# Transformer block with gated linear attention, sparse attention and gated feed-forward

A Trainium2 kernel in Tile, and a series of changes to it. Each change is traced through the code, then its result is given.

The kernel normalises 256 tokens, projects them through w_in, runs gated linear attention and three-branch sparse attention, adds the w_out product to the residual and finishes with a gated FFN of 11 blocks of 512 columns. In most products TensorE multiplies operands that ScalarE and VectorE split into a rounded hi part and a lo remainder, summing three products per weight slice into one of eight PSUM banks. The main generators are advanced by drive, which calls side() to resume small generators waiting in urgent and later, so Python resumption order fixes the code order of every instruction. Tiles come from tagged pools with fixed slot counts, and the framework derives semaphores from reads and writes of those tiles. Before the FFN, ffn_pools releases cp, sp and wp and opens new pools in their place; in the pairs of PAIRS7 gate and up products share seven multiplications instead of eight.

## The inputs

The reference program's inputs, by name, type and shape:

~~~text
x: float32 [1, 256, 2048]
attn_norm_g: float32 [1, 2048]
w_in: float32 [1, 2048, 5672]
gla_conv_w: float32 [1, 4, 2048]
gla_gate_w2: float32 [1, 16, 512]
gla_gate_b: float32 [1, 512]
gla_norm_g: float32 [1, 256]
nsa_q_norm_g: float32 [1, 128]
nsa_kc_norm_g: float32 [1, 128]
nsa_ks_norm_g: float32 [1, 128]
nsa_kw_norm_g: float32 [1, 128]
cmp_k_pos: float32 [1, 32, 128]
cmp_k_w1: float32 [1, 4096, 128]
cmp_k_w2: float32 [1, 128, 128]
cmp_v_pos: float32 [1, 32, 128]
cmp_v_w1: float32 [1, 4096, 128]
cmp_v_w2: float32 [1, 128, 128]
w_out: float32 [1, 2048, 2048]
ffn_norm_g: float32 [1, 2048]
w_gate: float32 [1, 2048, 5632]
w_up: float32 [1, 2048, 5632]
w_down: float32 [1, 5632, 2048]
~~~

## The kernel

This version passes the check below.

~~~python
from contextlib import ExitStack, nullcontext
import concourse.bass as bass
import concourse.tile as tile
from concourse import mybir
from concourse._compat import with_exitstack
from concourse.masks import make_identity
F32 = mybir.dt.float32
F32R = mybir.dt.float32r
BF16 = mybir.dt.bfloat16
AF = mybir.ActivationFunctionType
ALU = mybir.AluOpType
AX = mybir.AxisListType
P = 128
S = 256
NT = S // P
D = 2048
KT = D // P
DFF = 5632
FB = 512
NFB = DFF // FB
EPS = 1e-6
NEG = -1e30
ISQ = 128.0 ** -0.5
NCMP = 15
TAU = 16.0
WARM = (3, 2, 1)
LEVELS = (0, 1, 2, 4, 8, 16, 32, 64)
NLEV = len(LEVELS)
C_LR, C_GO, C_NQ, C_KC, C_KS, C_KW, C_NG = 2048, 2064, 3088, 4112, 4624, 5136, 5648
@with_exitstack
def kernel_body(
    ctx: ExitStack, tc: tile.TileContext, x, attn_norm_g, w_in, conv_w, gate_w2, gate_b, gla_norm_g,
    q_g, kc_g, ks_g, kw_g, k_pos, k_w1, k_w2, v_pos, v_w1, v_w2, w_out, ffn_norm_g, w_gate, w_up, w_down,
    out,
):
    nc = tc.nc
    act, mm = nc.scalar.activation, nc.tensor.matmul
    TT, TS, STT = nc.vector.tensor_tensor, nc.vector.tensor_scalar, nc.vector.scalar_tensor_tensor
    kp = ctx.enter_context(tc.tile_pool(name="kp", bufs=1))
    gp = ctx.enter_context(tc.tile_pool(name="gp", bufs=1))
    pp = ctx.enter_context(tc.tile_pool(name="pp", bufs=8, space=bass.MemoryType.PSUM))
    wp = tc.alloc_tile_pool(name="wp", bufs=2)
    sp = tc.alloc_tile_pool(name="sp", bufs=1)
    cp = tc.alloc_tile_pool(name="cp", bufs=1)
    n_tiles = [0]
    def slot(pool, tag, bufs):
        def f(shape, dt=F32):
            n_tiles[0] += 1
            return pool.tile([P] + list(shape), dt, tag=tag, bufs=bufs, name=f"{tag}_{n_tiles[0]}")
        return f
    g4, g2, g1, small = slot(gp, "g4", 24), slot(sp, "g2", 13), slot(sp, "g1", 7), slot(sp, "sm", 12)
    def bank():
        n_tiles[0] += 1
        return pp.tile([P, 512], F32, tag="bank", name=f"bank_{n_tiles[0]}")
    def behind(op):
        return tc.issue_after(op.ins) if op is not None else nullcontext()
    def f32(t):
        return t.bitcast(F32)
    urgent, later = [], []
    def side():
        for queue in (urgent, later):
            while queue:
                try:
                    next(queue[0])
                    return
                except StopIteration:
                    queue.pop(0)
    def drain(queue):
        while queue:
            for _ in queue.pop(0):
                pass
    def drive(mains, pace):
        credit = 0.0
        for m in mains:
            for units in m:
                credit += units
                while credit >= pace:
                    side()
                    credit -= pace
    last = {}
    def weight(tag, nk, w, bufs, dt=F32R):
        n_tiles[0] += 1
        t = wp.tile([P, (4 if tag == "raw" else 2) * 536], dt, tag=tag, bufs=bufs, name=f"{tag}_{n_tiles[0]}")
        return t[:, :nk * w].rearrange("p (k w) -> p k w", w=w)
    def load(src, nk, w):
        r = weight("raw", nk, w, 3, F32)
        last["dma"] = nc.sync.dma_start(r, src)
        return r
    def split(r, nk, w, k0=0, fine=False):
        res = []
        for k in range(k0, nk, 2):
            h, o = weight("hi", 2, w, 4), weight("lo", 2, w, 4)
            for i, n in ((0, 1), (1, 1)) if fine else ((0, 2),):
                act(h[:, i:i + n], r[:, k + i:k + i + n], AF.Copy)
                TT(o[:, i:i + n], r[:, k + i:k + i + n], f32(h[:, i:i + n]), ALU.subtract)
            res += [(h[:, 0], o[:, 0]), (h[:, 1], o[:, 1])]
        return res
    def fetch(mat, k0, nk, c0, w):
        return load(mat[k0 * P:(k0 + nk) * P, c0:c0 + w].rearrange("(k p) w -> p k w", p=P), nk, w)
    xv = x.rearrange("(t p) d -> p t d", p=P)
    NQ = 4
    def load_x(q):
        xt = g4([NT, 512])
        nc.sync.dma_start(xt, xv[:, :, q * 512:(q + 1) * 512])
        return xt
    def small_loads():
        nc.sync.dma_start(rows[0:16, :], ffn_norm_g.rearrange("o (c p) -> (o c) p", p=P))
        for i, a in enumerate((q_g, kc_g, ks_g, kw_g)):
            nc.sync.dma_start(rows[16 + i:17 + i, :], a)
        nc.sync.dma_start(rows2[0:64, :], conv_w.rearrange("o i (c p) -> (o i c) p", p=P))
        nc.sync.dma_start(rows2[64:96, :], k_pos[0])
        nc.sync.dma_start(rows2[96:128, :], v_pos[0])
        nc.sync.dma_start(w2b[0:16, :], gate_w2[0])
        nc.sync.dma_start(w2b[16:17, :], gate_b)
        nc.sync.dma_start(gng, gla_norm_g.to_broadcast([P, 256]))
        nc.sync.dma_start(cw2[:, 0, :], k_w2[0])
        nc.sync.dma_start(cw2[:, 1, :], v_w2[0])
    wi = w_in[0]
    W0 = 528
    rows0, rows, rows2 = g1([P]), g1([P]), g1([P])
    w2b = cp.tile([17, 512], F32, name="w2b")
    gng = cp.tile([P, 256], F32, name="gng")
    cw2 = cp.tile([P, 2, P], F32, name="cw2")
    nc.sync.dma_start(rows0[0:16, :], attn_norm_g.rearrange("o (c p) -> (o c) p", p=P))
    x_sb, first = [g4([NT, 512])], [weight("raw", 4, W0, 3, F32)]
    for c in range(2):
        k = slice(2 * c, 2 * c + 2)
        nc.sync.dma_start(x_sb[0][:, :, c * 256:(c + 1) * 256], xv[:, :, c * 256:(c + 1) * 256])
        nc.sync.dma_start(first[0][:, k], wi[2 * c * P:(2 * c + 2) * P, C_LR:C_LR + W0].rearrange("(k p) w -> p k w", p=P))
    x_sb.append(load_x(1))
    first.append(fetch(wi, 4, 4, C_LR, W0))
    x_sb += [load_x(2), load_x(3)]
    warm = g1([2, P])
    nc.vector.memset(warm, 0.0)
    act(g1([P]), warm[:, 0, :], AF.Silu)
    wb = bank()
    def warm_up(n):
        for _ in range(n):
            mm(wb[:, :256], warm[:, 0, :], warm, start=True, stop=True)
    warm_up(WARM[0])
    ident = kp.tile([P, P], F32, name="ident")
    make_identity(nc, ident)
    mhalf = kp.tile([P, 16], F32, name="mhalf")
    nc.gpsimd.memset(mhalf, -0.5)
    def transpose(o, i, n=P):
        return nc.tensor.transpose(o, i, ident[:n, :n])
    def rsqrt_(o, i):
        nc.gpsimd.tensor_tensor(o, i, mhalf[:i.shape[0], :i.shape[1]], ALU.pow)
    cols = kp.tile([P, 164], F32, name="cols")
    pc = bank()
    have_rows = transpose(pc[:, 0:16], rows0[:16, :], 16)
    have_cols = nc.vector.tensor_copy(cols[:, 0:16], pc[:, 0:16])
    ag, fg, gains = cols[:, 0:16], cols[:, 16:32], cols[:, 32:36]
    cw = cols[:, 36:100].rearrange("p (i c) -> p i c", i=4)
    pos = cols[:, 100:164].rearrange("p (w j) -> p w j", w=2)
    kgain = cp.tile([P, 3], F32, name="kgain")
    def cols_rest():
        for _ in range(8):
            yield
        with behind(last["dma"]):
            small_loads()
        for _ in range(20):
            yield
        pc = bank()
        transpose(pc[:, 0:P], rows2)
        transpose(pc[:, P:P + 20], rows[:20, :], 20)
        nc.vector.tensor_copy(cols[:, 36:164], pc[:, 0:P])
        nc.vector.tensor_copy(cols[:, 16:36], pc[:, P:P + 20])
        TS(kgain, gains[:, 1:4], gains[:, 0:1], None, ALU.mult)
    def flip(src, q, gcol, hi, lo):
        for pair in range(2):
            p = bank()
            for j in range(2):
                k = 2 * pair + j
                for t in range(NT):
                    last["t"] = transpose(p[:, j * S + t * P:j * S + (t + 1) * P], src[:, t, k * P:(k + 1) * P])
                yield
            for part in range(2):
                for j in range(2):
                    k = 2 * pair + j
                    g, v = gcol[:, 4 * q + k:4 * q + k + 1], p[:, j * S:(j + 1) * S]
                    if part == 0:
                        last["a"] = act(hi[:, k, :], v, AF.Copy, scale=g)
                    else:
                        STT(lo[:, k, :], v, g, f32(hi[:, k, :]), ALU.mult, ALU.subtract)
    def squares(src, q, ss):
        for t in range(NT):
            junk = g2([512])
            act(junk, src[:, t, :], AF.Square, accum_out=ss[:, t, q:q + 1])
    def rms(out, ss):
        ms = small([NT])
        nc.vector.tensor_reduce(ms, ss, AX.X, ALU.add)
        TS(ms, ms, 1.0 / D, EPS, ALU.mult, ALU.add)
        rsqrt_(out, ms)
    def chunk(banks, xh, xl, ws, first_, end, parts=((0, 512),), t_first=False):
        order = [(k, t) for k in range(4) for t in range(NT)]
        if t_first:
            order.sort(key=lambda kt: kt[1])
        for k, t in order:
            wh, wl = ws[k]
            for i, (a, m) in enumerate(((xh, wh), (xh, wl), (xl, wh))):
                for (off, w), bk in zip(parts, banks):
                    last["mm"] = mm(
                        bk[t], a[:, k, t * P:(t + 1) * P], m[:, off:off + w],
                        start=(first_ and k == 0 and i == 0), stop=(end and k == 3 and i == 2))
                yield 2
    n_h, n_l = [], []
    def proj(c0, evac, parts=((0, 512),), start=None):
        w = parts[-1][0] + parts[-1][1]
        banks = [[bank()[:, :pw] for _ in range(NT)] for _, pw in parts]
        ws = start(0) if start else None
        for q in range(NQ):
            if not start:
                ws = split(fetch(wi, 4 * q, 4, c0, w), 4, w)
            for i, u in enumerate(chunk(banks, n_h[q], n_l[q], ws, q == 0, q == 3, parts)):
                yield u
                if start and i == 6 and q < 3:
                    with behind(last["mm"] if q == 0 else None):
                        nxt = start(q + 1)
            if start and q < 3:
                ws = nxt
        evac(banks)
    ssx = cp.tile([P, NT, NQ], F32, name="ssx")
    rx = cp.tile([P, NT], F32, name="rx")
    rx2 = cp.tile([P, NT], F32, name="rx2")
    def first_chunk(q):
        hi, lo = g4([4, S], F32R), g4([4, S], F32R)
        n_h.append(hi)
        n_l.append(lo)
        r = first[q] if q < 2 else fetch(wi, 4 * q, 4, C_LR, W0)
        turn = flip(x_sb[q], q, ag, hi, lo)
        next(turn)
        next(turn)
        if q == 0:
            with behind(last["t"]):
                warm_up(WARM[1])
        next(turn)
        with behind(have_cols if q == 0 else None), behind(last["a"]):
            res = split(r, 2, W0, fine=q == 0)
        for _ in turn:
            pass
        if q == 0:
            with behind(last["t"]):
                warm_up(WARM[2])
        with behind(last["a"]):
            res += split(r, 4, W0, 2)
            squares(x_sb[q], q, ssx)
        if q == 3:
            rms(rx, ssx)
            TT(rx2, rx, rx, ALU.mult)
            urgent.append(cols_rest())
        return res
    lrT = cp.tile([17, S], F32, name="lrT")
    nc.gpsimd.memset(lrT, 1.0)
    gout = [g4([NT, 512]) for _ in range(2)]
    def ev_go(b):
        def f(banks):
            if b == 0:
                lr = small([NT, 16])
                for t in range(NT):
                    TS(lr[:, t, :], banks[0][t][:, 0:16], rx[:, t:t + 1], None, ALU.mult)
            for t in range(NT):
                at = 0
                for bk in banks:
                    src = bk[t][:, 16:] if b == 0 and at == 0 else bk[t]
                    n = src.shape[1]
                    act(gout[b][:, t, at:at + n], src, AF.Silu, scale=rx[:, t:t + 1])
                    at += n
            if b == 0:
                later.append(gla_gate(lr))
        return f
    lmask = cp.tile([P, NLEV, P], F32, name="lmask")
    cneg = cp.tile([P, 2, P], BF16, name="cneg")
    identb = cp.tile([P, P], BF16, name="identb")
    mneg = cp.tile([P, NT, NCMP], F32, name="mneg")
    mone = cp.tile([P, NT, NCMP], F32, name="mone")
    def affine(ap, pattern, base, cm, fill=0.0):
        nc.gpsimd.affine_select(
            out=ap, in_=ap, pattern=pattern, compare_op=ALU.is_ge, fill=fill, base=base, channel_multiplier=cm)
    def constants():
        nc.gpsimd.memset(lmask, ISQ)
        for li, l in enumerate(LEVELS):
            if l == 0:
                affine(lmask[:, li, :], [[-1, P]], 0, 1)
                affine(lmask[:, li, :], [[1, P]], 0, -1)
                continue
            nb = P // (2 * l)
            v = lmask[:, li, :].rearrange("p (b h i) -> p b h i", h=2, i=l)
            nc.gpsimd.memset(v[:, :, 0, :], 0.0)
            affine(v[:, :, 1, :], [[-2 * l, nb], [0, l]], 0, 1)
            affine(v[:, :, 1, :], [[2 * l, nb], [0, l]], l - 1, -1)
        cnegf = g1([2, P])
        nc.gpsimd.memset(cnegf, 0.0)
        affine(cnegf, [[0, 2], [-1, P]], 0, 1, NEG)
        nc.vector.tensor_copy(cneg, cnegf)
        nc.vector.tensor_copy(identb, ident)
        nc.gpsimd.memset(mneg, 0.0)
        affine(mneg, [[P, NT], [-16, NCMP]], -31, 1, NEG)
        nc.gpsimd.memset(mone, 1.0)
        affine(mone, [[P, NT], [-16, NCMP]], -31, 1, 0.0)
    dec = {}
    def gla_gate(lr):
        dec["f"], dec["r"] = g4([4, S]), g4([4, S])
        nc.gpsimd.memset(dec["r"], 0.0)
        for _ in range(20):
            yield
        p = bank()
        for t in range(NT):
            transpose(p[:16, t * P:(t + 1) * P], lr[:, t, :])
        nc.vector.tensor_copy(lrT[:16, :], p[:16, :S])
        for _ in range(24):
            yield
        z, pz = dec["f"], []
        for i in range(2):
            pz.append(bank())
            for h in range(2):
                c = (2 * i + h) * P
                mm(pz[i][:, h * S:(h + 1) * S], w2b[:, c:c + P], lrT, start=True, stop=True)
                yield
        for i in range(2):
            act(z[:, 2 * i:2 * i + 2, :], pz[i], AF.Abs)
        yield
        act(z, z, AF.Exp, scale=-1.0)
        for _ in range(4):
            yield
        act(z, z, AF.Ln, bias=1.0)
        for i in range(2):
            zi = z[:, 2 * i:2 * i + 2, :]
            STT(zi, pz[i].rearrange("p (h s) -> p h s", h=2), 0.0, zi, ALU.min, ALU.subtract)
        yield
    qT, kT = g4([4, S]), g4([4, S])
    v_sb = [g4([1024]) for _ in range(NT)]
    def turn_pair(src, pair):
        p = bank()
        for j in range(2):
            for t in range(NT):
                c = (2 * pair + j) * P
                transpose(p[:, j * S + t * P:j * S + (t + 1) * P], src[:, t, c:c + P])
            yield
        return p.rearrange("p (j s) -> p j s", j=2)
    def scaled(banks):
        u = g4([NT, 512])
        for t in range(NT):
            act(u[:, t, :], banks[0][t], AF.Copy, scale=rx[:, t:t + 1])
        return u
    def conv(u, ct, dst):
        for _ in range(8):
            yield
        for pair in range(2):
            ps = yield from turn_pair(u, pair)
            y = g2([2, S])
            for c in range(2):
                ch = ct + 2 * pair + c
                TS(y[:, c, :], ps[:, c, :], cw[:, 3, ch:ch + 1], None, ALU.mult)
                for i in range(1, 4):
                    STT(y[:, c, i:], ps[:, c, :S - i], cw[:, 3 - i, ch:ch + 1], y[:, c, i:], ALU.mult, ALU.add)
            yield from dst(pair, y)
    def ev_conv(ct, dst):
        def f(banks):
            urgent.append(conv(scaled(banks), ct, dst))
        return f
    def to_qk(dst):
        def f(pair, y):
            act(dst[:, 2 * pair:2 * pair + 2, :], y, AF.Silu)
            yield
        return f
    def to_v(b):
        def f(pair, y):
            act(y, y, AF.Silu)
            c0 = (4 * b + 2 * pair) * P
            for _ in range(10):
                yield
            p = bank()
            for t in range(NT):
                for c in range(2):
                    transpose(p[:, t * S + c * P:t * S + (c + 1) * P], y[:, c, t * P:(t + 1) * P])
                yield
            for t in range(NT):
                nc.scalar.copy(v_sb[t][:, c0:c0 + 2 * P], p[:, t * S:(t + 1) * S])
        return f
    m_h, m_l = {}, {}
    def gla_decay(hp):
        e = dec[hp] = {}
        hs = slice(2 * hp, 2 * hp + 2)
        def cut(a, l):
            return a.rearrange("p h (n r i) -> p (h n) r i", r=2, i=l)
        f_, r_, q_, k_ = (a[:, hs, :] for a in (dec["f"], dec["r"], qT, kT))
        for l in LEVELS[1:]:
            e[l] = g2([2, S])
            f, r, q, k, ev = (cut(a, l) for a in (f_, r_, q_, k_, e[l]))
            n = f.shape[1]
            act(ev[:, :, 1, :], f[:, :, 1, :], AF.Exp, scale=1.0 / TAU)
            if l > 1:
                act(ev[:, :, 0, :], r[:, :, 0, :], AF.Exp, scale=1.0 / TAU)
            yield
            yield
            TT(r[:, :, 0, :], r[:, :, 0, :], f[:, :, 1, l - 1:l].to_broadcast([P, n, l]), ALU.add)
            TT(f[:, :, 1, :], f[:, :, 1, :], f[:, :, 0, l - 1:l].to_broadcast([P, n, l]), ALU.add)
            if l > 1:
                TT(ev[:, :, 0, :], ev[:, :, 0, :], k[:, :, 0, :], ALU.mult)
            else:
                nc.vector.tensor_copy(ev[:, :, 0, :], k[:, :, 0, :])
            TT(ev[:, :, 1, :], ev[:, :, 1, :], q[:, :, 1, :], ALU.mult)
            yield
            yield
        off = e["off"] = g2([2, S])
        for b, (a, m) in enumerate(((r_, k_), (f_, q_))):
            tb = slice(b * P, (b + 1) * P)
            act(off[:, :, tb], a[:, :, tb], AF.Exp, scale=1.0 / TAU)
            TT(off[:, :, tb], off[:, :, tb], m[:, :, tb], ALU.mult)
        yield
    def gla_scores(h, b, res):
        tb = slice(b * P, (b + 1) * P)
        m, e = g4([NLEV, P]), dec[h // 2]
        for half in range(2):
            p = bank()
            for j in range(4):
                l = LEVELS[4 * half + j]
                u, w = (e[l][:, h % 2, tb],) * 2 if l else (kT[:, h, tb], qT[:, h, tb])
                mm(p[:, j * P:(j + 1) * P], u, w, start=True, stop=True)
                yield
            TT(m[:, 4 * half:4 * half + 4, :], p.rearrange("p (l t) -> p l t", l=4),
               lmask[:, 4 * half:4 * half + 4, :], ALU.mult)
        sc = g1([P])
        nc.vector.tensor_reduce(sc, m.rearrange("p l t -> p t l"), AX.X, ALU.add)
        res["s"] = sc
    def gla_out(h, r0, r1):
        pof = bank()
        off = dec[h // 2]["off"][:, h % 2, :]
        mm(pof[:, 0:P], off[:, 0:P], off[:, P:], start=True, stop=True)
        yield
        sof = g1([P])
        act(sof, pof[:, 0:P], AF.Copy, scale=ISQ)
        ve = slice(h * 256, (h + 1) * 256)
        po = bank()
        mm(po[:, 0:256], r0["s"], v_sb[0][:, ve], start=True, stop=True)
        yield
        mm(po[:, 256:512], r1["s"], v_sb[1][:, ve], start=True, stop=False)
        yield
        mm(po[:, 256:512], sof, v_sb[0][:, ve], start=False, stop=True)
        yield
        ss = small([NT])
        for t in range(NT):
            junk = g1([256])
            act(junk, po[:, t * 256:(t + 1) * 256], AF.Square, accum_out=ss[:, t:t + 1])
        ro = small([NT])
        TS(ro, ss, 1.0 / 256, EPS, ALU.mult, ALU.add)
        rsqrt_(ro, ro)
        y = g2([NT, 256])
        gv = slice((h % 2) * 256, (h % 2 + 1) * 256)
        for t in range(NT):
            STT(y[:, t, :], po[:, t * 256:(t + 1) * 256], ro[:, t:t + 1], gng, ALU.mult, ALU.mult)
            TT(y[:, t, :], y[:, t, :], gout[h // 2][:, t, gv], ALU.mult)
        urgent.append(gla_turn(h, y))
    def gla_turn(h, y):
        for _ in range(20):
            yield
        if h % 2 == 0:
            m_h[h // 2], m_l[h // 2] = g4([4, S], F32R), g4([4, S], F32R)
        p = bank()
        for j in range(2):
            for t in range(NT):
                transpose(p[:, j * S + t * P:j * S + (t + 1) * P], y[:, t, j * P:(j + 1) * P])
            yield
        put_mix(h // 2, slice(2 * (h % 2), 2 * (h % 2) + 2), slice(0, S), p.rearrange("p (j s) -> p j s", j=2))
    def in_parts(hi, lo, ps):
        act(hi, ps, AF.Copy)
        TT(lo, ps, f32(hi), ALU.subtract)
    def put_mix(i, js, ts, ps):
        in_parts(m_h[i][:, js, ts], m_l[i][:, js, ts], ps)
    def gla_mix():
        units = [(h, b) for h in range(4) for b in range(NT)]
        res = {u: {} for u in units}
        yield from gla_decay(0)
        nxt = iter(())
        for i, (h, b) in enumerate(units):
            if i == 1:
                nxt = gla_decay(1)
            if i == 4:
                yield from nxt
            for _ in gla_scores(h, b, res[h, b]):
                yield
                next(nxt, None)
            if b == 0 and h > 0:
                yield from gla_out(h - 1, res[h - 1, 0], res[h - 1, 1])
        for _ in range(7):
            yield
        yield from gla_out(3, res[3, 0], res[3, 1])
    st = {}
    def ev_kc(banks):
        urgent.append(turn_kc(scaled(banks)))
    def turn_kc(u):
        for _ in range(8):
            yield
        st["uT"] = g4([2, 2, S])
        for pair in range(2):
            ps = yield from turn_pair(u, pair)
            nc.scalar.copy(st["uT"][:, pair], ps)
        later.insert(1 if later else 0, compress())
    def ev_kv(br):
        def f(banks):
            if br == 0:
                for name, shape in (("kh", [2, 2, S]), ("kl", [2, 2, S]), ("vh", [2, NT, S]), ("vl", [2, NT, S])):
                    st[name] = g4(shape, F32R)
            if br == 1:
                gate = st["gate"] = cp.tile([P, NT, 24], F32, name="gate")
            for t in range(NT):
                pv = banks[1][t][:, :S]
                vh = st["vh"][:, br, t, :]
                act(vh, pv, AF.Copy, scale=rx[:, t:t + 1])
                STT(st["vl"][:, br, t, :], pv, rx[:, t:t + 1], f32(vh), ALU.mult, ALU.subtract)
                key_norm(br, t, banks[0][t])
                if br == 1:
                    gt = small([24])
                    TS(gt, banks[1][t][:, S:], rx[:, t:t + 1], -1.0, ALU.mult, ALU.mult)
                    TS(gt, gt, 80.0, None, ALU.min)
                    act(gt, gt, AF.Exp)
                    TS(gt, gt, 1.0, None, ALU.add)
                    nc.vector.reciprocal(gate[:, t, :], gt)
        return f
    def key_norm(br, t, ps):
        ss = small([2])
        for h in range(2):
            junk = g1([P])
            act(junk, ps[:, h * P:(h + 1) * P], AF.Square, accum_out=ss[:, h:h + 1])
        rk = small([2])
        TS(rk, ss, rx2[:, t:t + 1], 1.0 / 128, ALU.mult, ALU.mult)
        TS(rk, rk, EPS, None, ALU.add)
        rsqrt_(rk, rk)
        TS(rk, rk, rx[:, t:t + 1], None, ALU.mult)
        kk = g1([2, P])
        for h in range(2):
            TS(kk[:, h, :], ps[:, h * P:(h + 1) * P], rk[:, h:h + 1], None, ALU.mult)
        urgent.append(key_turn(br, t, kk))
    def key_turn(br, t, kk):
        for _ in range(12):
            yield
        p = bank()
        for h in range(2):
            transpose(p[:, h * P:(h + 1) * P], kk[:, h, :])
        yield
        g, pv = kgain[:, 1 + br:2 + br], p[:, :S].rearrange("p (h s) -> p h s", h=2)
        kh, kl = (st[name][:, br, :, t * P:(t + 1) * P] for name in ("kh", "kl"))
        act(kh, pv, AF.Copy, scale=g)
        STT(kl, pv, g, f32(kh), ALU.mult, ALU.subtract)
    kcm = cp.tile([P, 2 * NCMP], F32, name="kcm")
    vcm = [cp.tile([NCMP, 2, P], F32R, name=f"vcm{i}") for i in range(2)]
    N2 = 2 * NCMP
    def compress():
        uT = st["uT"]
        for w, w1 in enumerate((k_w1, v_w1)):
            ph = bank()
            nc.vector.memset(ph[:, :P], 0.0)
            for half in range(2):
                j0 = 16 * half
                r = load(w1[0, half * 2048:(half + 1) * 2048, :].rearrange("(j p) h -> p j h", p=P), 16, P)
                blk = g2([16, 2, NCMP])
                for h in range(2):
                    u = uT[:, w, h, j0:j0 + 240].rearrange("p (n j) -> p j n", j=16)
                    TT(blk[:, :, h, :], u, pos[:, w, j0:j0 + 16].unsqueeze(2).to_broadcast([P, 16, NCMP]), ALU.add)
                for _ in range(9):
                    yield
                for j in range(16):
                    g = 32 * (j % 4)
                    mm(ph[g:g + N2, :P], blk[:, j].rearrange("p h n -> p (h n)"), r[:, j, :], start=(half == 0 and j < 4),
                       stop=(half == 1 and j >= 12), tile_position=(0, g), skip_group_check=True)
                    if j % 16 == 15:
                        yield
            hs = g1([P])
            nc.vector.tensor_copy(hs, ph[:, :P])
            for _ in range(6):
                yield
            pt = bank()
            transpose(pt[:, :P], hs)
            hid = g1([32])
            nc.vector.tensor_reduce(hid, pt[:, :P].rearrange("p (g m) -> p m g", g=4), AX.X, ALU.add)
            act(hid, hid, AF.Silu)
            for _ in range(5):
                yield
            pk = bank()
            if w == 0:
                mm(pk[:N2, :P], hid[:, :N2], cw2[:, 0, :], start=True, stop=True)
                ss = small([1])
                junk = g1([P])
                act(junk[:N2], pk[:N2, :P], AF.Square, accum_out=ss[:N2])
                TS(ss[:N2], ss[:N2], 1.0 / 128, EPS, ALU.mult, ALU.add)
                rk = small([1])
                rsqrt_(rk[:N2], ss[:N2])
                kk = g1([P])
                TS(kk[:N2], pk[:N2, :P], rk[:N2], None, ALU.mult)
                for _ in range(25):
                    yield
                pt = bank()
                transpose(pt[:, :N2], kk[:N2, :], N2)
                TS(kcm, pt[:, :N2], kgain[:, 0:1], None, ALU.mult)
            else:
                for h in range(2):
                    mm(pk[:NCMP, h * P:(h + 1) * P], hid[:, h * NCMP:(h + 1) * NCMP], cw2[:, 1, :], start=True, stop=True)
                in_parts(vcm[0], vcm[1], pk[:NCMP, :S].rearrange("p (h d) -> p h d", h=2))
            yield
    nq, sc = {}, {}
    def ev_nq(kv):
        def f(banks):
            ss = small([NT, 4])
            q = g4([NT, 512])
            for t in range(NT):
                for j in range(4):
                    junk = g1([P])
                    act(junk, banks[0][t][:, j * P:(j + 1) * P], AF.Square, accum_out=ss[:, t, j:j + 1])
                nc.vector.tensor_copy(q[:, t, :], banks[0][t])
            s_ = sc[kv] = cp.tile([P, NT, 4], F32, name=f"sc{kv}")
            for t in range(NT):
                TS(s_[:, t, :], ss[:, t, :], rx2[:, t:t + 1], 1.0 / 128, ALU.mult, ALU.mult)
            TS(s_, s_, EPS, None, ALU.add)
            rsqrt_(s_.rearrange("p t h -> p (t h)"), s_.rearrange("p t h -> p (t h)"))
            for t in range(NT):
                TS(s_[:, t, :], s_[:, t, :], rx[:, t:t + 1], ISQ, ALU.mult, ALU.mult)
            urgent.append(turn_q(kv, q))
        return f
    def turn_q(kv, q):
        for _ in range(11):
            yield
        qf, qh, ql = g4([4, S]), g4([4, S], F32R), g4([4, S], F32R)
        for pair in range(2):
            js = slice(2 * pair, 2 * pair + 2)
            ps = yield from turn_pair(q, pair)
            in_parts(qh[:, js], ql[:, js], ps)
            nc.scalar.copy(qf[:, js], ps)
        nq[kv] = qf, qh, ql
    def nsa_scores(kv, t, res):
        ns, tb = (t + 1) * P, slice(t * P, (t + 1) * P)
        scv = sc[kv][:, t, :]
        qf, qh, ql = (a[:, :, tb] for a in nq[kv])
        kh, kl = (st[name][:, :, kv, :ns] for name in ("kh", "kl"))
        gv = st["gate"][:, t, 12 * kv:12 * kv + 12].rearrange("p (h b) -> p b h", b=3)
        pr = [g4([2, 2, ns]) for _ in range(2)] if t else [g4([4, 2, ns])]
        pr = [pr[j // 2][:, j % 2] if t else pr[0][:, j] for j in range(4)]
        mxs, nb, sums = small([4, 2]), small([4, 2]), small([4, 2])
        pc_ = bank()
        for j in range(4):
            p = bank()
            sv = p[:, :2 * ns].rearrange("p (b s) -> p b s", b=2)
            for i, (a, b) in enumerate(((qh, kh), (qh, kl), (ql, kh))):
                mm(sv, a[:, j], b, start=(i == 0), stop=False, skip_group_check=True)
                yield
            mm(sv[:, :, t * P:], identb, cneg, start=False, stop=True, skip_group_check=True)
            mm(pc_[:, j * NCMP:(j + 1) * NCMP], qf[:, j], kcm[:, kv * NCMP:(kv + 1) * NCMP],
               start=True, stop=True)
            yield
            nc.vector.tensor_reduce(mxs[:, j, :], sv, AX.X, ALU.max)
            TS(nb[:, j, :], mxs[:, j, :], scv[:, j:j + 1], -1.0, ALU.mult, ALU.mult)
            for b in range(2):
                act(pr[j][:, b, :], sv[:, b, :], AF.Exp, bias=nb[:, j, b:b + 1], scale=scv[:, j:j + 1],
                    accum_out=sums[:, j, b:b + 1])
        c = small([4, NCMP])
        TT(c, pc_[:, :4 * NCMP].rearrange("p (h n) -> p h n", h=4), scv.unsqueeze(2).to_broadcast([P, 4, NCMP]), ALU.mult)
        TT(c, c, mneg[:, t, :].unsqueeze(1).to_broadcast([P, 4, NCMP]), ALU.add)
        mx = small([4])
        nc.vector.tensor_reduce(mx, c, AX.X, ALU.max)
        TT(c, c, mx.unsqueeze(2).to_broadcast([P, 4, NCMP]), ALU.subtract)
        act(c, c, AF.Exp)
        sm = small([4])
        nc.vector.tensor_reduce(sm, c, AX.X, ALU.add)
        nc.vector.reciprocal(sm, sm)
        TT(sm, sm, gv[:, 0, :], ALU.mult)
        TT(c, c, mone[:, t, :].unsqueeze(1).to_broadcast([P, 4, NCMP]), ALU.mult)
        TT(c, c, sm.unsqueeze(2).to_broadcast([P, 4, NCMP]), ALU.mult)
        rs = small([4, 2])
        nc.vector.reciprocal(rs, sums)
        TT(rs, rs, gv[:, 1:3, :].rearrange("p b h -> p h b"), ALU.mult)
        for j in range(4):
            for b in range(2):
                TS(pr[j][:, b, :], pr[j][:, b, :], rs[:, j, b:b + 1], None, ALU.mult)
        res.update(pr=pr, c=c)
    def nsa_out(kv, t, res):
        pr, c, tb = res["pr"], res["c"], slice(t * P, (t + 1) * P)
        if t == 0:
            m_h[2 + kv], m_l[2 + kv] = g4([4, S], F32R), g4([4, S], F32R)
        todo = [None] + [(b, s_) for b in range(2) for s_ in range(t + 1)]
        pts = []
        def turn(i):
            pt = bank()
            n = P if i else NCMP
            for j in range(4):
                src = pr[j][:, todo[i][0], todo[i][1] * P:(todo[i][1] + 1) * P] if i else c[:, j, :]
                transpose(pt[:n, j * P:(j + 1) * P], src)
                if j % 2:
                    yield
            pts.append((g2([512], F32R)[:n], g2([512], F32R)[:n]))
            in_parts(*pts[i], pt[:n, :])
        po = bank()
        yield from turn(0)
        for i, at in enumerate(todo):
            if i + 1 < len(todo):
                yield from turn(i + 1)
            vh, vl = (st[v][:, at[0], at[1], kv * P:(kv + 1) * P] for v in ("vh", "vl")) if i else (v[:, kv, :] for v in vcm)
            for j, (v, p) in enumerate(((vh, pts[i][0]), (vh, pts[i][1]), (vl, pts[i][0]))):
                mm(po, v, p, start=(i == 0 and j == 0), stop=(i == len(todo) - 1 and j == 2))
                yield
        put_mix(2 + kv, slice(0, 4), tb, po.rearrange("p (j s) -> p j s", j=4))
    def nsa_mix():
        tiles = [(kv, t) for kv in range(2) for t in range(NT)]
        res = {u: {} for u in tiles}
        def ready(u):
            while u[0] not in nq:
                yield
        for i, u in enumerate(tiles):
            yield from ready(u)
            yield from nsa_scores(*u, res[u])
            if i:
                yield from nsa_out(*tiles[i - 1], res[tiles[i - 1]])
        for _ in range(2):
            yield
        yield from nsa_out(*tiles[-1], res[tiles[-1]])
    h_sb = []
    hT_h, hT_l = [], []
    ssh = kp.tile([P, NT, NQ], F32, name="ssh")
    hscale, hback = kp.tile([P, NT], F32, name="hscale"), kp.tile([P, NT], F32, name="hback")
    def w_out_half(half):
        for n in range(4):
            banks = [bank() for _ in range(NT)]
            for c in range(2):
                i = 2 * half + c
                ws = split(fetch(w_out[0], 4 * i, 4, n * 512, 512), 4, 512)
                yield from chunk([banks], m_h[i], m_l[i], ws, c == 0, c == 1)
            for t in range(NT):
                TT(h_sb[n][:, t, :], banks[t], h_sb[n][:, t, :], ALU.add)
            if half:
                hi, lo = g4([4, S], F32R), g4([4, S], F32R)
                hT_h.append(hi)
                hT_l.append(lo)
                urgent.append(turn_h(n, hi, lo))
    PAIRS7 = (0, 2, 4)
    forms = {}
    turned = set()
    def pair_forms(pair, v):
        f = g2([4, P])
        a0, a1, b0, b1 = v[:, 0, :P], v[:, 0, P:], v[:, 1, :P], v[:, 1, P:]
        TT(f[:, 0], b1, a1, ALU.subtract)
        TT(f[:, 1], f[:, 0], b0, ALU.subtract)
        TT(f[:, 2], b0, b1, ALU.subtract)
        TT(f[:, 3], a0, f[:, 1], ALU.add)
        r = forms[pair] = g4([2, 4, P], F32R)
        in_parts(r[:, 0], r[:, 1], f)
    def turn_h(n, hi, lo):
        for _ in range(4 if n < 3 else 0):
            yield
        squares(h_sb[n], n, ssh)
        if n == 0:
            TS(hback, ssh[:, :, 0], 1.0 / 512, EPS, ALU.mult, ALU.add)
            rsqrt_(hscale, hback)
            TT(hback, hback, hscale, ALU.mult)
        hs = g4([NT, 512])
        for t in range(NT):
            act(hs[:, t, :], h_sb[n][:, t, :], AF.Copy, scale=hscale[:, t:t + 1])
        for pair in range(2):
            p = bank()
            for j in range(2):
                k = 2 * pair + j
                for t in range(NT):
                    transpose(p[:, j * S + t * P:j * S + (t + 1) * P], hs[:, t, k * P:(k + 1) * P])
                yield
            v = g2([2, S])
            for j in range(2):
                k = 2 * pair + j
                g = fg[:, 4 * n + k:4 * n + k + 1]
                act(v[:, j, :], p[:, j * S:(j + 1) * S], AF.Copy, scale=g)
            ks = slice(2 * pair, 2 * pair + 2)
            in_parts(hi[:, ks, :], lo[:, ks, :], v)
            turned.update((4 * n + 2 * pair, 4 * n + 2 * pair + 1))
            if 2 * n + pair in PAIRS7:
                pair_forms(2 * n + pair, v)
    rf = kp.tile([P, NT], F32, name="rf")
    fw = {}
    def ffn_pools():
        nonlocal g2, small, wp
        for pool in (cp, sp, wp):
            pool.release()
        fs = ctx.enter_context(tc.tile_pool(name="fs", bufs=1, reuse_waits="tile"))
        wp = ctx.enter_context(tc.tile_pool(name="fw", bufs=1, reuse_waits="tile"))
        g2, small = slot(fs, "f2", 10), slot(fs, "fm", 4)
        for tag, bufs in (("fhi", 4), ("flo", 4), ("fraw", 3)):
            fw[tag] = slot(wp, tag, bufs)
    def load4(parts):
        r, at = fw["fraw"]([4, 512]), 0
        for mat, k0, nk, c0 in parts:
            nc.sync.dma_start(r[:, at:at + nk], mat[k0 * P:(k0 + nk) * P, c0:c0 + 512].rearrange("(k p) w -> p k w", p=P))
            at += nk
        return r
    def parts_of(src):
        n = src.shape[1]
        hi, lo = fw["fhi"]([4, 512], F32R), fw["flo"]([4, 512], F32R)
        in_parts(hi[:, :n], lo[:, :n], src)
        return hi, lo
    def gate_up(fb, aTs, before):
        hi, lo = g4([4, S], F32R), g4([4, S], F32R)
        aTs.append((hi, lo))
        banks = {}
        todo = dict.fromkeys((1, 5, 6, 7), 3 * len(PAIRS7))
        todo.update(dict.fromkeys((2, 3, 4), 3 * len(PAIRS7) + 6 * (8 - len(PAIRS7))))
        todo[8] = 6 * (8 - len(PAIRS7))
        def product(q, a, w, k):
            if q not in banks:
                banks[q] = bank()
                new = True
            else:
                new = False
            for i, (x, m) in enumerate(((a[0], w[0]), (a[0], w[1]), (a[1], w[0]))):
                todo[q] -= 1
                mm(banks[q], x, m[:, k], start=new and i == 0, stop=todo[q] == 0)
        def tokens(k, t):
            assert k in turned
            return tuple(x[k // 4][:, k % 4, t * P:(t + 1) * P] for x in (hT_h, hT_l))
        for pair in range(8):
            a, b = 2 * pair, 2 * pair + 1
            r = load4([(m[0], a, 2, fb * FB) for m in (w_gate, w_up)])
            if pair in PAIRS7:
                w = parts_of(r[:, 0:3])
                s1, s2 = g4([2, 512]), g4([2, 512])
                TT(s1, r[:, 1:3], r[:, 3:4].to_broadcast([P, 2, 512]), ALU.add)
                TT(s2[:, 0], s1[:, 1], r[:, 1], ALU.add)
                TT(s2[:, 1], s2[:, 0], r[:, 0], ALU.add)
                f = [tuple(forms[pair][:, i, j] for i in range(2)) for j in range(4)]
                product(1, tokens(b, 0), w, 1)
                yield 2
                product(2, tokens(a, 0), w, 0)
                yield 2
                product(3, f[3], w, 2)
                yield 2
                w = fw["fhi"]([4, 512], F32R), fw["flo"]([4, 512], F32R)
                in_parts(w[0][:, 0:2], w[1][:, 0:2], s1)
                in_parts(w[0][:, 2:4], w[1][:, 2:4], s2)
                for q, x, k in ((5, f[0], 0), (7, f[2], 1), (6, f[1], 2), (4, tokens(a, 1), 3)):
                    product(q, x, w, k)
                    yield 2
            else:
                w = parts_of(r)
                for q, t, m in ((2, 0, 0), (3, 0, 1), (4, 1, 0), (8, 1, 1)):
                    for j in range(2):
                        product(q, tokens(a + j, t), w, 2 * m + j)
                        yield 2
            if pair == PAIRS7[-1]:
                q1, u, q5u, q7u, q57u = (g2([512]) for _ in range(5))
                act(q1, banks[1], AF.Copy)
                TT(u, banks[6], q1, ALU.add)
                TT(q5u, banks[5], u, ALU.subtract)
                TT(q7u, banks[7], u, ALU.add)
                TT(q57u, banks[5], q7u, ALU.subtract)
                if before is not None:
                    urgent.append(before)
        if fb == 0:
            drain(urgent)
            rms(rf, ssh)
            TT(rf, rf, hback, ALU.mult)
        gs = []
        for t, (g, gq, u_, uq) in enumerate(((q1, 2, q5u, 3), (q7u, 4, q57u, 8))):
            TT(g, banks[gq], g, ALU.add)
            act(g, g, AF.Silu, scale=rf[:, t:t + 1])
            TT(u_, banks[uq], u_, ALU.add)
            STT(g, u_, rf[:, t:t + 1], g, ALU.mult, ALU.mult)
            gs.append(g)
        turns[fb] = turn_act(gs, hi, lo)
    turns = {}
    def turn_act(gs, hi, lo):
        for t in range(NT):
            ts = slice(t * P, (t + 1) * P)
            p = bank()
            for j in range(4):
                transpose(p[:, j * P:(j + 1) * P], gs[t][:, j * P:(j + 1) * P])
                if j % 2:
                    yield
            pv = p.rearrange("p (j s) -> p j s", j=4)
            in_parts(hi[:, :, ts], lo[:, :, ts], pv)
    def down(f0, aTs, last):
        for n in range(4):
            banks = [bank() for _ in range(NT)]
            for f, (ah, al) in enumerate(aTs):
                wh, wl = parts_of(load4([(w_down[0], 4 * (f0 + f), 4, n * 512)]))
                ws = [(wh[:, k], wl[:, k]) for k in range(4)]
                end = f == len(aTs) - 1
                yield from chunk([banks], ah, al, ws, f == 0, end, t_first=last and end)
            for t in range(NT):
                for c in range(0, 512, 256 if last else 512):
                    cs = slice(c, c + (256 if last else 512))
                    TT(h_sb[n][:, t, cs], banks[t][:, cs], h_sb[n][:, t, cs], ALU.add)
                    if last:
                        nc.sync.dma_start(out[t * P:(t + 1) * P, n * 512 + c:n * 512 + c + 256], h_sb[n][:, t, cs])
    drive([proj(C_LR, ev_go(0), ((0, 256), (256, 272)), first_chunk)], 2)
    constants()
    drive([proj(C_GO + 512, ev_go(1)), proj(0, ev_conv(0, to_qk(qT))), proj(512, ev_conv(4, to_qk(kT))),
           proj(1024, ev_conv(8, to_v(0))), proj(1536, ev_conv(12, to_v(1)))], 1.5)
    later.append(gla_mix())
    drive([proj(C_KC, ev_kc), proj(C_KS, ev_kv(0), ((0, 256), (256, 256))),
           proj(C_KW, ev_kv(1), ((0, 256), (256, 280))), proj(C_NQ, ev_nq(0))], 2.5)
    later.append(nsa_mix())
    drive([proj(C_NQ + 512, ev_nq(1))], 2.5)
    h_sb += [load_x(q) for q in range(NQ)]
    drive([w_out_half(0)], 2)
    drain(urgent)
    drain(later)
    drive([w_out_half(1)], 6)
    ffn_pools()
    groups = [range(0, 3), range(3, 6), range(6, 9), range(9, 11)]
    for i, fbs in enumerate(groups):
        aTs = []
        for f in fbs:
            drive([gate_up(f, aTs, turns.get(f - 1) if f > fbs[0] else None)], 2 if f == 0 else 3)
        urgent.append(turns[fbs[-1]])
        drive([down(fbs[0], aTs, i == len(groups) - 1)], 3)
_INS = ['x', 'attn_norm_g', 'w_in', 'gla_conv_w', 'gla_gate_w2', 'gla_gate_b', 'gla_norm_g', 'nsa_q_norm_g',
        'nsa_kc_norm_g', 'nsa_ks_norm_g', 'nsa_kw_norm_g', 'cmp_k_pos', 'cmp_k_w1', 'cmp_k_w2', 'cmp_v_pos',
        'cmp_v_w1', 'cmp_v_w2', 'w_out', 'ffn_norm_g', 'w_gate', 'w_up', 'w_down']
def kernel(**inputs):
    import numpy as _np
    import concourse.bacc as _bacc
    import concourse.tile as _tile
    from concourse import mybir as _mybir
    from concourse.bass_utils import run_bass_kernel_spmd as _run
    nc = _bacc.Bacc("TRN2", target_bir_lowering=False, num_devices=1)
    arrays, args = {}, []
    for name in _INS:
        a = _np.ascontiguousarray(inputs[name])
        if name == 'x':
            a = a.reshape(S, D)
        arrays[f"in_{name}_dram"] = a
        args.append(nc.dram_tensor(f"in_{name}_dram", a.shape, _mybir.dt.from_np(a.dtype), kind="ExternalInput").ap())
    args.append(nc.dram_tensor("out_0_dram", (S, D), _mybir.dt.float32, kind="ExternalOutput").ap())
    with _tile.TileContext(nc) as tc:
        kernel_body(tc, *args)
    r = _run(nc, [arrays], core_ids=[0])
    return r.results[0]["out_0_dram"].reshape(1, S, D)
~~~

## The check

Each version is built for the chip and then run in the instruction-level simulator with its race detector on. The run must end, and the outputs must be finite and agree with the reference within bounds. A version can fail by a data race (a PSUM bank conflict among them), a semaphore race, a deadlock, NaN or inf, wrong values, a read of memory that it has not written, or a refusal by the build. The simulator fills memory that was never written with NaN and refuses most reads of bytes that still belong to an earlier tile. Tile gives a tile its slot at its first write; tiles of one tag take their slots in the order in which the code first writes them, while other ready work may be reordered; a deadlock over slots is found when the kernel is built.

## Change 1, to the kernel above

~~~diff
--- before.py
+++ after.py
@@ -24,6 +24,7 @@
 NCMP = 15
 TAU = 16.0
 WARM = (3, 2, 1)
+LINE = 256
 LEVELS = (0, 1, 2, 4, 8, 16, 32, 64)
 NLEV = len(LEVELS)
 C_LR, C_GO, C_NQ, C_KC, C_KS, C_KW, C_NG = 2048, 2064, 3088, 4112, 4624, 5136, 5648
@@ -43,12 +44,12 @@
     sp = tc.alloc_tile_pool(name="sp", bufs=1)
     cp = tc.alloc_tile_pool(name="cp", bufs=1)
     n_tiles = [0]
-    def slot(pool, tag, bufs):
+    def slot(pool, tag, bufs, align=None):
         def f(shape, dt=F32):
             n_tiles[0] += 1
-            return pool.tile([P] + list(shape), dt, tag=tag, bufs=bufs, name=f"{tag}_{n_tiles[0]}")
+            return pool.tile([P] + list(shape), dt, tag=tag, bufs=bufs, name=f"{tag}_{n_tiles[0]}", align_bytes=align)
         return f
-    g4, g2, g1, small = slot(gp, "g4", 24), slot(sp, "g2", 13), slot(sp, "g1", 7), slot(sp, "sm", 12)
+    g4, g2, g1, small = slot(gp, "g4", 24, LINE), slot(sp, "g2", 13), slot(sp, "g1", 7), slot(sp, "sm", 12)
     def bank():
         n_tiles[0] += 1
         return pp.tile([P, 512], F32, tag="bank", name=f"bank_{n_tiles[0]}")
@@ -80,8 +81,12 @@
     last = {}
     def weight(tag, nk, w, bufs, dt=F32R):
         n_tiles[0] += 1
-        t = wp.tile([P, (4 if tag == "raw" else 2) * 536], dt, tag=tag, bufs=bufs, name=f"{tag}_{n_tiles[0]}")
-        return t[:, :nk * w].rearrange("p (k w) -> p k w", w=w)
+        if tag == "raw":
+            t = wp.tile([P, 4 * 536], dt, tag=tag, bufs=bufs, name=f"{tag}_{n_tiles[0]}")
+            return t[:, :nk * w].rearrange("p (k w) -> p k w", w=w)
+        line = LINE // 4
+        t = wp.tile([P, 2, 9 * line], dt, tag=tag, bufs=bufs, name=f"{tag}_{n_tiles[0]}", align_bytes=LINE)
+        return t[:, :nk, :w]
     def load(src, nk, w):
         r = weight("raw", nk, w, 3, F32)
         last["dma"] = nc.sync.dma_start(r, src)
@@ -731,6 +736,8 @@
                 hT_l.append(lo)
                 urgent.append(turn_h(n, hi, lo))
     PAIRS7 = (0, 2, 4)
+    OLD = (1, 3)
+    ORDER0 = OLD + (0, 2, 5, 4, 6, 7)
     forms = {}
     turned = set()
     def pair_forms(pair, v):
@@ -780,9 +787,9 @@
         wp = ctx.enter_context(tc.tile_pool(name="fw", bufs=1, reuse_waits="tile"))
         g2, small = slot(fs, "f2", 10), slot(fs, "fm", 4)
         for tag, bufs in (("fhi", 4), ("flo", 4), ("fraw", 3)):
-            fw[tag] = slot(wp, tag, bufs)
+            fw[tag] = slot(wp, tag, bufs, LINE)
     def load4(parts):
-        r, at = fw["fraw"]([4, 512]), 0
+        r, at = fw["fraw"]([4, 512]) if fw else weight("raw", 4, 512, 3, F32), 0
         for mat, k0, nk, c0 in parts:
             nc.sync.dma_start(r[:, at:at + nk], mat[k0 * P:(k0 + nk) * P, c0:c0 + 512].rearrange("(k p) w -> p k w", p=P))
             at += nk
@@ -796,6 +803,7 @@
         hi, lo = g4([4, S], F32R), g4([4, S], F32R)
         aTs.append((hi, lo))
         banks = {}
+        last7 = max(PAIRS7, key=(ORDER0 if fb == 0 else range(8)).index)
         todo = dict.fromkeys((1, 5, 6, 7), 3 * len(PAIRS7))
         todo.update(dict.fromkeys((2, 3, 4), 3 * len(PAIRS7) + 6 * (8 - len(PAIRS7))))
         todo[8] = 6 * (8 - len(PAIRS7))
@@ -807,11 +815,13 @@
                 new = False
             for i, (x, m) in enumerate(((a[0], w[0]), (a[0], w[1]), (a[1], w[0]))):
                 todo[q] -= 1
-                mm(banks[q], x, m[:, k], start=new and i == 0, stop=todo[q] == 0)
+                mm(banks[q], x, m[k] if isinstance(m, tuple) else m[:, k], start=new and i == 0, stop=todo[q] == 0)
         def tokens(k, t):
             assert k in turned
             return tuple(x[k // 4][:, k % 4, t * P:(t + 1) * P] for x in (hT_h, hT_l))
-        for pair in range(8):
+        for at, pair in enumerate(ORDER0 if fb == 0 else range(8)):
+            if fb == 0 and at == len(OLD):
+                ffn_pools()
             a, b = 2 * pair, 2 * pair + 1
             r = load4([(m[0], a, 2, fb * FB) for m in (w_gate, w_up)])
             if pair in PAIRS7:
@@ -834,12 +844,12 @@
                     product(q, x, w, k)
                     yield 2
             else:
-                w = parts_of(r)
+                w = parts_of(r) if fw else tuple(zip(*split(r, 4, 512)))
                 for q, t, m in ((2, 0, 0), (3, 0, 1), (4, 1, 0), (8, 1, 1)):
                     for j in range(2):
                         product(q, tokens(a + j, t), w, 2 * m + j)
                         yield 2
-            if pair == PAIRS7[-1]:
+            if pair == last7:
                 q1, u, q5u, q7u, q57u = (g2([512]) for _ in range(5))
                 act(q1, banks[1], AF.Copy)
                 TT(u, banks[6], q1, ALU.add)
@@ -899,7 +909,6 @@
     drain(urgent)
     drain(later)
     drive([w_out_half(1)], 6)
-    ffn_pools()
     groups = [range(0, 3), range(3, 6), range(6, 9), range(9, 11)]
     for i, fbs in enumerate(groups):
         aTs = []
~~~

The change aligns g4 and weight tiles to 256 bytes and runs pairs 1 and 3 of the first FFN block from the old wp pool, with ffn_pools() called after them inside gate_up. Two things are to be checked: whether every turn_h step using sp tiles is issued before ffn_pools releases that pool, and whether product receives matching hi and lo slices from the zipped split result.

`drive([w_out_half(1)], 6)` makes 16 side() calls after the first `turn_h` is queued. The four generators take 9, 9, 9 and 5 resumptions, and a call that exhausts one also resumes the next. So `turn_h(0)` ends, `turn_h(1)` has had eight, and 15 resumptions remain, worth 13 calls. `gate_up(0)` runs at pace 2, one call per `yield 2`; pairs 1 and 3 yield eight times each. `urgent` is empty after 13 of those 16 calls, and only afterwards does `at == len(OLD)` reach `ffn_pools()`. All `turn_h` work on sp tiles, and all products on the old hi and lo tiles, stand before the release, which runs cp, sp, wp against the allocation order wp, sp, cp.

`split(r, 4, 512)` returns four (hi, lo) pairs in k order, so `tuple(zip(*...))` holds four hi slices in `w[0]` and four lo slices in `w[1]`. Both are tuples, so `m[k]` is a [128, 512] slice. `2 * m + j` gives 0 and 1 for gate, 2 and 3 for up, the order in which `load4` fills r. Later pairs pass tiles and use `m[:, k]`.

Verdict: it passes the check.

Result: the version passed the check.

## Change 2, on top of change 1

~~~diff
--- before.py
+++ after.py
@@ -849,7 +849,7 @@
                     for j in range(2):
                         product(q, tokens(a + j, t), w, 2 * m + j)
                         yield 2
-            if pair == last7:
+            if pair == PAIRS7[-1]:
                 q1, u, q5u, q7u, q57u = (g2([512]) for _ in range(5))
                 act(q1, banks[1], AF.Copy)
                 TT(u, banks[6], q1, ALU.add)
@@ -909,6 +909,7 @@
     drain(urgent)
     drain(later)
     drive([w_out_half(1)], 6)
+    ffn_pools()
     groups = [range(0, 3), range(3, 6), range(6, 9), range(9, 11)]
     for i, fbs in enumerate(groups):
         aTs = []
~~~

The change calls ffn_pools() before the FFN groups, keeps the call inside gate_up, and forms q1 through q57u when pair equals PAIRS7[-1]. Two things are to be checked: whether each of cp, sp and wp is released only once and in stack order, and whether PAIRS7[-1] is the last of the PAIRS7 pairs in ORDER0, so that banks 1, 5, 6 and 7 are complete.

`wp`, `sp` and `cp` are allocated in that order, and `for pool in (cp, sp, wp):` releases them in reverse. The top-level `ffn_pools()` after `drive([w_out_half(1)], 6)` does this once, rebinds `wp` to the new pool and fills `fw`. `gate_up(0)` then walks `ORDER0`, starting with pairs 1 and 3. With `fw` filled these use `fw["fraw"]` and `parts_of`, and nothing stops them: slices 2 and 3 are turned already, 6 and 7 by the first side() call.

At the third entry, `fb == 0` and `at == len(OLD)` with `len(OLD)` equal to 2, so `ffn_pools()` runs again. Its loop begins with `cp`, which the top-level call has released; no line allocates cp anew. `pool.release()` is asked for a pool that is no longer held, and the build stops there, before sp, in the same state, and before `wp`, which now names the FFN pool.

In `ORDER0` the pairs 0, 2 and 4 stand at indices 2, 3 and 5, so `PAIRS7[-1]` is the last of them and banks 1, 5, 6 and 7 would be complete. The second release decides.

Verdict: the build refuses it.

Result: the version was refused by the build.

~~~text
AssertionError: Pool already released
  line 917, in kernel_body: drive([gate_up(f, aTs, turns.get(f - 1) if f > fbs[0] else None)], 2 if f == 0 else 3)
  line 76, in drive: for units in m:
  line 824, in gate_up: ffn_pools()
  line 785, in ffn_pools: pool.release()
~~~

## Change 3, to the kernel above

~~~diff
--- before.py
+++ after.py
@@ -805,9 +805,9 @@
                 new = True
             else:
                 new = False
-            for i, (x, m) in enumerate(((a[0], w[0]), (a[0], w[1]), (a[1], w[0]))):
+            for i, (x, m) in enumerate(((a[0], w[k][0]), (a[0], w[k][1]), (a[1], w[k][0]))):
                 todo[q] -= 1
-                mm(banks[q], x, m[:, k], start=new and i == 0, stop=todo[q] == 0)
+                mm(banks[q], x, m, start=new and i == 0, stop=todo[q] == 0)
         def tokens(k, t):
             assert k in turned
             return tuple(x[k // 4][:, k % 4, t * P:(t + 1) * P] for x in (hT_h, hT_l))
~~~

The change makes product take its two weight operands as w[k][0] and w[k][1] and pass them to the matmul without a further index. Two things are to be checked: whether every w that gate_up hands to product is a sequence of (hi, lo) pairs indexed by k, and whether each m is a 128-partition, 512-column slice that fits banks[q].

`parts_of` ends with `return hi, lo`, two tiles of shape [128, 4, 512], and the second w of a `PAIRS7` pair is likewise `fw["fhi"]([4, 512], F32R), fw["flo"]([4, 512], F32R)`. Every w has two entries chosen by part, while the K slice lies in the second dimension of the tiles. Pair 0 comes first and opens with `product(1, tokens(b, 0), w, 1)`; `assert k in turned` holds for slice 1. Here `w[k]` is `w[1]`, the lo tile, and `w[1][0]` indexes its dim 0, which is the partition dimension.

That operand has shape [4, 512], so its leading dimension is 4. The stationary operand from `tokens(1, 0)` has 128 partitions and 128 columns. A matmul contracts over the leading dimension of both, 128 against 4, so `mm(banks[q], x, m, start=new and i == 0, stop=todo[q] == 0)` is refused at i == 0 of the first product. The 512 columns alone would fit the bank.

A second fault lies in `product(3, f[3], w, 2)`, where `w[2]` exceeds a two-entry tuple. It comes two products later, so the build stops before it.

Verdict: the build refuses it.

Result: the version was refused by the build.

~~~text
AssertionError: matmul contraction dimension (K) mismatch: lhsT has 128, rhs has 4
  line 907, in kernel_body: drive([gate_up(f, aTs, turns.get(f - 1) if f > fbs[0] else None)], 2 if f == 0 else 3)
  line 75, in drive: for units in m:
  line 824, in gate_up: product(1, tokens(b, 0), w, 1)
  line 810, in product: mm(banks[q], x, m, start=new and i == 0, stop=todo[q] == 0)
~~~
